# A change to a kernel

A Trainium2 kernel in Tile for eight cores. Each change is traced through the code before it is run; then its result is given, and at the end why.

## The inputs

From the reference program:

~~~python
D_MODEL = 1024
BATCH = 1
SEQ = 512
DEPTH = 1
CHUNK = 64
MIX_WIDTH = D_MODEL
HEAD_DIM = 64
ATTN_WIDTH = MIX_WIDTH // 2
RWKV_WIDTH = MIX_WIDTH - ATTN_WIDTH
ATTN_Q_HEADS = ATTN_WIDTH // HEAD_DIM
ATTN_KV_HEADS = 2
ATTN_GROUP = ATTN_Q_HEADS // ATTN_KV_HEADS
WINDOW = 128
WINDOW_CHUNKS = WINDOW // CHUNK
ROPE_THETA = 10000.0
RWKV_HEADS = RWKV_WIDTH // HEAD_DIM
RWKV_N = HEAD_DIM
D_DECAY_LORA = 32
D_AAA_LORA = 32
D_GATE_LORA = 96
D_FF = 2816
NORM_EPS = 1e-5
RWKV_GN_EPS = 64e-5
MASK_VALUE = -1e30
Q_COLS = ATTN_Q_HEADS * HEAD_DIM
KV_COLS = ATTN_KV_HEADS * HEAD_DIM
ATTN_COLS = Q_COLS + 2 * KV_COLS
RWKV_R_END = RWKV_WIDTH
RWKV_K_END = 2 * RWKV_WIDTH
RWKV_V_END = 3 * RWKV_WIDTH
RWKV_W_END = RWKV_V_END + D_DECAY_LORA
RWKV_A_END = RWKV_W_END + D_AAA_LORA
RWKV_COLS = RWKV_A_END + D_GATE_LORA
IN_COLS = ATTN_COLS + RWKV_COLS
kernel_name = "hymba_swa_sink_rwkv7_macaron"
~~~

The reference program's inputs, by name, type and shape, before any split over the cores:

~~~text
x: bfloat16 [1, 512, 1024]
ffn1_norm: bfloat16 [1024]
ffn1_w_gate: bfloat16 [1024, 2816]
ffn1_w_up: bfloat16 [1024, 2816]
ffn1_w_down: bfloat16 [2816, 1024]
mix_norm: bfloat16 [1024]
w_in: bfloat16 [1024, 2464]
attn_sinks: bfloat16 [8]
rwkv_shift_mu: bfloat16 [1696]
rwkv_w0: bfloat16 [512]
rwkv_w2: bfloat16 [32, 512]
rwkv_a0: bfloat16 [512]
rwkv_a2: bfloat16 [32, 512]
rwkv_g2: bfloat16 [96, 512]
rwkv_k_k: bfloat16 [512]
rwkv_k_a: bfloat16 [512]
rwkv_r_k: bfloat16 [8, 64]
rwkv_ln_w: bfloat16 [512]
rwkv_ln_b: bfloat16 [512]
w_out: bfloat16 [1024, 1024]
ffn2_norm: bfloat16 [1024]
ffn2_w_gate: bfloat16 [1024, 2816]
ffn2_w_up: bfloat16 [1024, 2816]
ffn2_w_down: bfloat16 [2816, 1024]
final_norm: bfloat16 [1024]
~~~

## The kernel

This version passes the check below.

~~~python
import math
from contextlib import ExitStack
import ml_dtypes
import numpy as np
import concourse.bass as bass
from concourse import mybir
BF = mybir.dt.bfloat16
F32 = mybir.dt.float32
I32 = mybir.dt.int32
ALU = mybir.AluOpType
ACTF = mybir.ActivationFunctionType
AX = ("core_a", "core_b", "hbm")
GROUPS = [list(range(8))]
D = 1024
FF = 352
MT = ((0, 128), (128, 128), (256, 96))
CDEC = 0.5 * math.exp(-0.5)
MAGIC = 1597463007.0 - 2.0**22 - 2.0**30
def input_shard_spec():
    return {
        "ffn1_w_gate": (None, AX),
        "ffn1_w_up": (None, AX),
        "ffn1_w_down": (AX, None),
        "ffn2_w_gate": (None, AX),
        "ffn2_w_up": (None, AX),
        "ffn2_w_down": (AX, None),
        "attn_sinks": (AX,),
        "rwkv_w0": (AX,),
        "rwkv_w2": (None, AX),
        "rwkv_a0": (AX,),
        "rwkv_a2": (None, AX),
        "rwkv_g2": (None, AX),
        "rwkv_k_k": (AX,),
        "rwkv_k_a": (AX,),
        "rwkv_r_k": (AX, None),
        "rwkv_ln_w": (AX,),
        "rwkv_ln_b": (AX,),
    }
def _consts():
    p = np.arange(128)
    ident = np.eye(128, dtype=np.float32)
    sel = (p[:, None] % 16 == np.arange(16)[None, :]).astype(np.float32)
    same = (p[:, None] // 64) == (p[None, :] // 64)
    strict = ((p[:, None] < p[None, :]) & same).astype(np.float32)
    incl = ((p[:, None] <= p[None, :]) & same).astype(np.float32)
    ones = np.ones((128, 128), np.float32)
    blk2 = (p[:, None] // 64 == np.arange(2)[None, :]).astype(np.float32)
    id64 = (p[:, None] % 64 == np.arange(64)[None, :]).astype(np.float32)
    cb = np.concatenate([sel, 0.25 * sel, strict, incl, ones, blk2, id64], axis=1)
    pos = np.arange(512, dtype=np.float32)
    inv = (np.float32(10000.0) ** (-np.arange(0, 64, 2, dtype=np.float32) / np.float32(64))).astype(np.float32)
    ang = (pos[:, None] * inv[None, :]).astype(np.float32)
    cos, sin = np.cos(ang), np.sin(ang)
    cos2 = np.concatenate([cos, cos], 1).T
    sin2 = np.concatenate([-sin, sin], 1).T
    cs = np.stack([cos2, sin2], 1).reshape(64, 2, 2, 2, 128).transpose(2, 3, 0, 1, 4)
    cs = cs.transpose(1, 2, 0, 3, 4).reshape(128, 512)
    smask = np.ones((128, 130), np.float32)
    smask[:, 0] = 0.0
    smask[:, 65] = 0.0
    cf = np.concatenate([cs, smask], axis=1).astype(np.float32)
    return ident.astype(ml_dtypes.bfloat16), cb.astype(ml_dtypes.bfloat16), cf
def kernel(tc, ins, outs):
    nc = tc.nc
    V, S, T, P, SY = nc.vector, nc.scalar, nc.tensor, nc.gpsimd, nc.sync
    id_np, cb_np, cf_np = _consts()
    id_d = nc.inline_tensor(id_np, name="cst_i")
    cb_d = nc.inline_tensor(cb_np, name="cst_b")
    cf_d = nc.inline_tensor(cf_np, name="cst_f")
    with tc.sbuf_pool(name="w", bufs=1) as wp, tc.sbuf_pool(name="act", bufs=2) as ap, tc.psum_pool(
        name="ps", bufs=1
    ) as pp:
        def wt(shape, dt, name, tag=None):
            return wp.tile(shape, dt, name=name, tag=tag or name)
        def st(shape, dt, name, bufs=2):
            return ap.tile(shape, dt, name=name, tag=name, bufs=bufs)
        def pmm(shape=(128, 512), dt=F32):
            return pp.tile(list(shape), dt, name="pmm", tag="mm", bufs=3)
        def psm(shape, dt=F32):
            return pp.tile(list(shape), dt, name="psm", tag="s", bufs=4)
        def pz(shape, dt=F32):
            return pp.tile(list(shape), dt, name="pz", tag="z", bufs=1)
        cb = wt([128, cb_np.shape[1]], BF, "cb")
        cf = wt([128, cf_np.shape[1]], F32, "cf")
        xt = wt([128, 4, D], BF, "xt")
        wg1, wu1 = wt([128, 8, FF], BF, "wg1"), wt([128, 8, FF], BF, "wu1")
        wd1 = wt([128, 3, D], BF, "wd1")
        xo = wt([64, D], BF, "xo")
        prm = wt([48, 128], BF, "prm")
        pr1 = wt([8, 128], BF, "pr1")
        ident = wt([128, 128], BF, "ident")
        wrkv = wt([128, 8, 3, 64], BF, "wrkv")
        wlo = wt([128, 8, 160], BF, "wlo")
        wqkv = wt([128, 8, 384], BF, "wqkv")
        lor = wt([128, 2, 128], BF, "lor")
        g2 = wt([96, 64], BF, "g2")
        lnw, lnb = wt([128, 64], BF, "lnw"), wt([128, 64], BF, "lnb")
        snk = wt([128, 1], BF, "snk")
        wout = wt([128, D], BF, "wout")
        pid = SY.partition_id()
        kvo = (pid // 4) * 64
        x3 = ins["x"][0]
        S.dma_start(out=ident[:], in_=id_d[:])
        SY.dma_start(out=xt[:, 0], in_=x3[0:128])
        S.dma_start(out=pr1[:], in_=ins["ffn1_norm"].rearrange("(a b) -> a b", b=128))
        S.dma_start(out=xt[:, 1], in_=x3[128:256])
        wg_s = ins["ffn1_w_gate"].rearrange("(o p) f -> p o f", p=128)
        wu_s = ins["ffn1_w_up"].rearrange("(o p) f -> p o f", p=128)
        for k in (0, 4):
            SY.dma_start(out=wg1[:, k : k + 4], in_=wg_s[:, k : k + 4])
            SY.dma_start(out=wu1[:, k : k + 4], in_=wu_s[:, k : k + 4])
        def load_down(dst, src):
            SY.dma_start(out=dst[:, 0:2], in_=src[0:256].rearrange("(o p) f -> p o f", p=128))
            SY.dma_start(out=dst[0:96, 2], in_=src[256:352])
        SY.dma_start(out=xt[:, 2], in_=x3[256:384])
        SY.dma_start(out=xt[:, 3], in_=x3[384:512])
        load_down(wd1, ins["ffn1_w_down"])
        SY.dma_start(out=cb[:], in_=cb_d[:])
        xv = x3.rearrange("(i t) d -> i t d", i=4)
        SY.dma_start(out=xo[:], in_=xv[:, bass.ds(pid * 16, 16)])
        w_in = ins["w_in"].rearrange("(o p) f -> p o f", p=128)
        w_r = w_in[:, :, 768:2304].rearrange("p o (j c) -> p o j c", j=3)
        SY.dma_start(out=wlo[:], in_=w_in[:, :, 2304:2464])
        for j in range(3):
            SY.dma_start(out=wrkv[:, :, j], in_=w_r[:, :, j, bass.ds(pid * 64, 64)])
        SY.dma_start(out=wqkv[:, :, 0:64], in_=w_in[:, :, bass.ds(pid * 64, 64)])
        SY.dma_start(out=wqkv[:, :, 128:192], in_=w_in[:, :, bass.ds(kvo + 512, 64)])
        SY.dma_start(out=wqkv[:, :, 256:320], in_=w_in[:, :, bass.ds(kvo + 640, 64)])
        SY.dma_start(out=cf[:], in_=cf_d[:])
        V.memset(prm[:], 0.0)
        for n, nm in enumerate(("mix_norm", "ffn2_norm", "final_norm")):
            P.dma_start(out=prm[8 * n : 8 * n + 8], in_=ins[nm].rearrange("(a b) -> a b", b=128))
        mu = ins["rwkv_shift_mu"]
        mu3 = mu[0:1536].rearrange("(a c) -> a c", a=3)
        SY.dma_start(out=prm[32:35, 0:64], in_=mu3[:, bass.ds(pid * 64, 64)])
        P.dma_start(out=prm[35:36, 0:64], in_=mu[1536:1600].unsqueeze(0))
        for n, nm in enumerate(("rwkv_w0", "rwkv_a0", "rwkv_k_k", "rwkv_k_a")):
            P.dma_start(out=prm[36 + n : 37 + n, 0:64], in_=ins[nm][:].unsqueeze(0))
        P.dma_start(out=prm[40:41, 0:64], in_=ins["rwkv_r_k"][:])
        P.dma_start(out=prm[41:42, 0:96], in_=mu[1600:1696].unsqueeze(0))
        V.memset(lor[:], 0.0)
        SY.dma_start(out=lor[0:32, 0, 0:64], in_=ins["rwkv_w2"][:])
        SY.dma_start(out=lor[32:64, 1, 0:64], in_=ins["rwkv_a2"][:])
        SY.dma_start(out=g2[:], in_=ins["rwkv_g2"][:])
        SY.dma_start(out=snk[:], in_=ins["attn_sinks"][:].partition_broadcast(128))
        SY.dma_start(out=lnw[:], in_=ins["rwkv_ln_w"][:].partition_broadcast(128))
        SY.dma_start(out=lnb[:], in_=ins["rwkv_ln_b"][:].partition_broadcast(128))
        SY.dma_start(out=wout[0:64], in_=ins["w_out"][bass.ds(pid * 64, 64)])
        SY.dma_start(out=wout[64:128], in_=ins["w_out"][bass.ds(pid * 64 + 512, 64)])
        sel1, sel4 = cb[:, 0:16], cb[:, 16:32]
        mask2 = cb[:, 32:288]
        ones = cb[:, 288:416]
        blk2 = cb[:, 416:418]
        id64 = cb[:, 418:482]
        cs = cf[:, 0:512].rearrange("p (h s t) -> p h s t", h=2, s=2)
        smask = cf[:, 512:642]
        warm = wt([128, 512], BF, "warm")
        V.memset(warm[:], 0.0)
        onesf = wt([128, 128], F32, "onesf")
        P.memset(onesf[:], 1.0)
        rc1 = wt([128, 4, D], BF, "rc1")
        rco = wt([128, 4, D], BF, "rco")
        rc2 = wt([128, 4, D], BF, "rc2")
        ha = [wt([128, 8, 8, 2, 16], BF, "ha%d" % h) for h in range(2)]
        hb = [wt([128, 8, 8, 2, 16], BF, "hb%d" % h) for h in range(2)]
        yo = [wt([128, 2, D], BF, "yo%d" % h) for h in range(2)]
        def rsqrt(x, n, scale, eps, name):
            v, y, a = st([128, n], F32, name + "v"), st([128, n], F32, name + "y"), st([128, n], F32, name + "a")
            V.tensor_scalar(
                out=v[:], in0=x, scalar1=-0.5 * scale, scalar2=-0.5 * eps, op0=ALU.mult, op1=ALU.add
            )
            V.tensor_scalar(
                out=y[:].bitcast(I32), in0=v[:].bitcast(I32), scalar1=-0.5, scalar2=MAGIC, op0=ALU.mult, op1=ALU.add
            )
            for _ in range(2):
                V.tensor_tensor(out=a[:], in0=y[:], in1=y[:], op=ALU.mult)
                V.tensor_tensor(out=a[:], in0=a[:], in1=v[:], op=ALU.mult)
                V.scalar_tensor_tensor(out=y[:], in0=a[:], scalar=1.5, in1=y[:], op0=ALU.add, op1=ALU.mult)
            return y
        with tc.collective(
            replica_groups=GROUPS,
            shared_outs=[rc1[:], rco[:], rc2[:], ha[0][:], ha[1][:], hb[0][:], hb[1][:], yo[0][:], yo[1][:]],
            sems=18,
        ) as cc:
            sems = list(cc.sems)
            def exchange(out, src, **kw):
                s = sems.pop(0)
                inc = cc.remote_dma_broadcast_einops(out, src, remote_sem=s, **kw)
                cc.wait_inc(s, inc, acquire=[out])
            pp1 = psm([128, 8], BF)
            T.transpose(pp1[:], pr1[:], ident[0:8, 0:8])
            g1 = wt([128, 8], F32, "g1")
            V.tensor_copy(g1[:], pp1[:])
            h0 = wt([128, 8, 512], BF, "h0")
            ssx = wt([128, 4], F32, "ssx")
            rx = [None, None]
            rb = [None, None]
            def x_load(i):
                pt = psm([128, 8, 128], BF)
                for k in range(8):
                    T.transpose(pt[:, k], xt[:, i, 128 * k : 128 * k + 128], ident[:])
                tk = slice(128 * i, 128 * i + 128)
                V.tensor_tensor(
                    out=h0[:, 0:5, tk],
                    in0=pt[:, 0:5],
                    in1=g1[:, 0:5].unsqueeze(2).broadcast_to([128, 5, 128]),
                    op=ALU.mult,
                )
                for k in range(5, 8):
                    S.activation(out=h0[:, k, tk], in_=pt[:, k], func=ACTF.Copy, scale=g1[:, k : k + 1])
            def x_sq(i):
                junk = st([128, D], BF, "junk", bufs=1)
                S.activation(out=junk[:], in_=xt[:, i], func=ACTF.Square, accum_out=ssx[:, i : i + 1])
            def x_norm(h):
                rx[h] = rsqrt(ssx[:, 2 * h : 2 * h + 2], 2, 1.0 / D, 1e-5, "nx")
                dg = st([128, 2, 128], F32, "dg", bufs=1)
                for i in range(2):
                    V.tensor_scalar(
                        out=dg[:, i], in0=ident[:], scalar1=rx[h][:, i : i + 1], scalar2=None, op0=ALU.mult
                    )
                prb = psm([128, 256])
                T.matmul(prb[:], lhsT=onesf[:], rhs=dg[:].rearrange("p i t -> p (i t)"), start=True, stop=True)
                rb[h] = st([128, 256], F32, "rb")
                S.copy(rb[h][:], prb[:])
            def params():
                V.tensor_copy(prm[32:41, 64:128], prm[32:41, 0:64])
                V.tensor_copy(lor[64:96, 0, 64:128], lor[0:32, 0, 0:64])
                V.tensor_copy(lor[96:128, 1, 64:128], lor[32:64, 1, 0:64])
                pps = psm([128, 48], BF)
                T.transpose(pps[:], prm[:], ident[0:48, 0:48])
                V.tensor_copy(par[:], pps[:])
                V.tensor_scalar(out=par2[:, 0:2], in0=par[:, 36:38], scalar1=0.5, scalar2=None, op0=ALU.mult)
                V.tensor_scalar(out=par2[:, 2:3], in0=par[:, 39:40], scalar1=0.5, scalar2=None, op0=ALU.mult)
                V.tensor_scalar(
                    out=par2[:, 3:4], in0=par[:, 39:40], scalar1=-1.0, scalar2=1.0, op0=ALU.mult, op1=ALU.add
                )
                V.tensor_scalar(out=par2[:, 4:5], in0=par[:, 38:39], scalar1=-0.5, scalar2=None, op0=ALU.mult)
                V.tensor_scalar(
                    out=par2[:, 5:10], in0=par[:, 32:37], scalar1=-1.0, scalar2=1.0, op0=ALU.mult, op1=ALU.add
                )
                V.tensor_scalar(
                    out=par2[:, 10:11], in0=par[:, 41:42], scalar1=-1.0, scalar2=1.0, op0=ALU.mult, op1=ALU.add
                )
                V.tensor_scalar(out=nsn[:], in0=snk[:], scalar1=-1.0, scalar2=None, op0=ALU.mult)
                V.tensor_copy(snf[:], snk[:])
                V.tensor_scalar(out=g2h[:], in0=g2[:], scalar1=0.5, scalar2=None, op0=ALU.mult)
            par, par2 = wt([128, 48], F32, "par"), wt([128, 11], F32, "par2")
            snf, nsn = wt([128, 1], F32, "snf"), wt([128, 1], F32, "nsn")
            g2h = wt([96, 64], BF, "g2h")
            gm, gf, gl = (par[:, 8 * n : 8 * n + 8] for n in range(3))
            mus = [par[:, 32 + n : 33 + n] for n in range(4)]
            mugd = par[0:96, 41:42]
            kk_p, rk_p = par[:, 38:39], par[:, 40:41]
            w0h, a0h, kah, kac, kkn = (par2[:, n : n + 1] for n in range(5))
            nus = [par2[:, 5 + n : 6 + n] for n in range(4)]
            nugd = par2[0:96, 10:11]
            xT = [wt([128, 2, 8, 32], F32, "xT%d" % n) for n in range(4)]
            def x_own():
                pxo = psm([128, 8, 64], BF)
                for k in range(8):
                    T.transpose(pxo[:, k], xo[:, 128 * k : 128 * k + 128], ident[0:64, 0:64])
                S.copy(
                    xT[0][:].rearrange("p h k c -> p k h c"),
                    pxo[:].rearrange("p k (h c) -> p k h c", h=2),
                )
            def partial(i, lhs, rhs, rc, scale=None):
                part = st([128, D], BF, "part", bufs=3)
                for n in range(2):
                    ps = pmm()
                    for j, (l, r) in enumerate(zip(lhs, rhs)):
                        T.matmul(ps[:], lhsT=l, rhs=r[:, 512 * n : 512 * n + 512], start=j == 0, stop=j == len(lhs) - 1)
                    yield 0.65
                    dst = part[:, 512 * n : 512 * n + 512]
                    if n == 0 or i % 2 == 0:
                        S.activation(out=dst, in_=ps[:], func=ACTF.Copy, scale=1.0 if scale is None else scale)
                    elif scale is None:
                        V.tensor_copy(dst, ps[:])
                    else:
                        V.tensor_scalar(out=dst, in0=ps[:], scalar1=scale, scalar2=None, op0=ALU.mult)
                exchange(rc[:, i], part[:], rearrange="R (S q) f -> S (R q) f")
            def ffn(h, rhs, wg, wu, wd, rc, norm=None):
                H = st([128, 3, 256], BF, "H")
                pss, heads = [], {}
                split = (0, 4, 8) if norm is not None and h == 0 else (0, 8)
                def gate_up(m, k0, k1):
                    o, n = MT[m]
                    for gu, w in enumerate((wg, wu)):
                        for k in range(k0, k1):
                            first = k == 0 and gu == 0
                            with ExitStack() as es:
                                if not first:
                                    es.enter_context(tc.issue_after(heads[m].ins))
                                mm = T.matmul(
                                    pss[m][:n, gu],
                                    lhsT=w[:, k, o : o + n],
                                    rhs=rhs(k),
                                    start=first,
                                    stop=k == 7,
                                    skip_group_check=True,
                                )
                            if first:
                                heads[m] = mm
                def glu(m):
                    o, n = MT[m]
                    ps = pss[m]
                    th, t = st([128, 256], F32, "th"), st([128, 256], F32, "tg")
                    gt = ps[:n, 0]
                    if norm is not None:
                        gn = st([128, 256], F32, "gn")
                        V.tensor_tensor(out=gn[:n], in0=ps[:n, 0], in1=norm[0][h][:n], op=ALU.mult)
                        gt = gn[:n]
                    S.activation(out=th[:n], in_=gt, func=ACTF.Tanh, scale=0.5)
                    V.scalar_tensor_tensor(out=t[:n], in0=th[:n], scalar=1.0, in1=gt, op0=ALU.add, op1=ALU.mult)
                    V.tensor_tensor(out=H[:n, m], in0=t[:n], in1=ps[:n, 1], op=ALU.mult)
                if len(split) == 3:
                    pss.extend(pmm([128, 2, 256]) for _ in range(3))
                    for a, b in zip(split[:-1], split[1:]):
                        if b == 8:
                            x_load(2)
                            x_load(3)
                        for m in range(3):
                            gate_up(m, a, b)
                            yield 0.86
                            if m == 2 and b == 4:
                                x_norm(0)
                            if b == 8:
                                glu(m)
                    yield "gu"
                    yield 1.7
                else:
                    for m in range(3):
                        pss.append(pmm([128, 2, 256]))
                        gate_up(m, 0, 4)
                        yield 0.86
                        gate_up(m, 4, 8)
                        yield 0.86
                        glu(m)
                for i in range(2):
                    yield from partial(
                        2 * h + i,
                        [H[:n, m, 128 * i : 128 * i + 128] for m, (o, n) in enumerate(MT)],
                        [wd[:n, m] for m, (o, n) in enumerate(MT)],
                        rc,
                        None if norm is None else norm[1][h][:, i : i + 1],
                    )
            def reduce_norm(h, rc, sel, n, gain, hdst, out_dt_name):
                ps = psm([128, 8, 2, 16])
                for i in range(2):
                    for k in range(8):
                        T.matmul(
                            ps[:, k, i], lhsT=rc[:, 2 * h + i, 128 * k : 128 * k + 128], rhs=sel, start=True, stop=True
                        )
                xn = xT[n + 1][:, h]
                V.tensor_tensor(out=xn, in0=ps[:].rearrange("p k i q -> p k (i q)"), in1=xT[n][:, h], op=ALU.add)
                sq = st([128, 8, 32], BF, "sq")
                S.activation(out=sq[:], in_=xn, func=ACTF.Square)
                xg = st([128, 8, 32], F32, "xg")
                V.tensor_tensor(out=xg[:], in0=xn, in1=gain.unsqueeze(2).broadcast_to([128, 8, 32]), op=ALU.mult)
                yield 1.2
                p2 = psm([128, 32])
                for k in range(8):
                    T.matmul(p2[:], lhsT=ones, rhs=sq[:, k], start=k == 0, stop=k == 7)
                r = rsqrt(p2[:], 32, 1.0 / D, 1e-5, "nr")
                hs = st([128, 8, 2, 16], BF, "hs")
                V.tensor_tensor(
                    out=hs[:].rearrange("p k i q -> p k (i q)"),
                    in0=xg[:],
                    in1=r[:].unsqueeze(1).broadcast_to([128, 8, 32]),
                    op=ALU.mult,
                )
                if hdst is not None:
                    exchange(hdst[:], hs[:], repeat="R p k i q -> S p R k i q")
                yield 1.6
                return hs
            St = [None]
            prev_a = [None]
            prev_g = [None]
            qk = wt([64, 2, 512], BF, "qk")
            vi = wt([128, 4, 64], BF, "vi")
            vm = wt([128, 5, 64], BF, "vm")
            zin = [wt([128, 2, 2, 64], BF, "zin%d" % h) for h in range(2)]
            bt = [wt([128, 2, 2, 64], BF, "bt%d" % h) for h in range(2)]
            kt = [wt([128, 2, 2, 64], BF, "kt%d" % h) for h in range(2)]
            lws = [wt([128, 2, 65], F32, "lws%d" % h) for h in range(2)]
            mixed = [wt([128, 2, 128], BF, "mixed%d" % h) for h in range(2)]
            def mix_init():
                for h in range(2):
                    P.memset(zin[h][:], 0.0)
                    P.memset(bt[h][:], 0.0)
                    P.memset(kt[h][:], 0.0)
                    P.memset(lws[h][:], 0.0)
                P.memset(vm[64:128, 0], 0.0)
                for a, b in ((64, 32), (96, 0), (192, 160), (224, 128)):
                    V.tensor_copy(wqkv[:, :, a : a + 32], wqkv[:, :, b : b + 32])
            def proj(h, dst, w):
                for k in range(8):
                    for i in range(2):
                        T.matmul(dst[64 * i : 64 * i + 64], lhsT=w[:, k], rhs=ha[h][:, :, k, i, :], start=k == 0, stop=k == 7)
            def mix(h):
                pr = pmm([128, 4, 128])
                mu_a = st([128, 4, 129], F32, "mu_a")
                xsh = {}
                def shift(j, nm, dt):
                    proj(h, pr[:, j], wrkv[:, :, j] if j < 3 else wlo[:, :, 0:64])
                    yield 0.5
                    S.activation(out=mu_a[:, j, 1:129], in_=pr[:, j], func=ACTF.Copy, scale=mus[j])
                    if h == 0:
                        V.memset(mu_a[0:64, j, 0:1], 0.0)
                    else:
                        V.tensor_copy(mu_a[0:64, j, 0:1], prev_a[0][64:128, j, 128:129])
                    V.tensor_copy(mu_a[64:128, j, 0:1], mu_a[0:64, j, 128:129])
                    o = st([128, 128], dt, nm)
                    V.scalar_tensor_tensor(
                        out=o[:], in0=pr[:, j], scalar=nus[j], in1=mu_a[:, j, 0:128], op0=ALU.mult, op1=ALU.add
                    )
                    return o
                wa = yield from shift(3, "wa_", BF)
                k_ = yield from shift(1, "k_", F32)
                tw = st([128, 128], BF, "tw")
                S.activation(out=tw[:], in_=wa[:], func=ACTF.Tanh)
                r_ = yield from shift(0, "r_", F32)
                v_ = yield from shift(2, "v_", BF)
                prev_a[0] = mu_a
                z = psm([128, 2, 128])
                T.matmul(z[:, 0], lhsT=lor[:, 0], rhs=tw[:], start=True, stop=True)
                T.matmul(z[:, 1], lhsT=lor[:, 1], rhs=wa[:], start=True, stop=True)
                yield 0.3
                thw, tha = st([128, 128], F32, "thw"), st([128, 128], F32, "tha")
                S.activation(out=thw[:], in_=z[:, 0], func=ACTF.Tanh, scale=0.5, bias=w0h)
                S.activation(out=tha[:], in_=z[:, 1], func=ACTF.Tanh, scale=0.5, bias=a0h)
                V.tensor_scalar(
                    out=lws[h][:, :, 1:65],
                    in0=thw[:].rearrange("p (c t) -> p c t", c=2),
                    scalar1=1.0,
                    scalar2=None,
                    op0=ALU.add,
                )
                cu = st([128, 2, 65], F32, "cu")
                V.tensor_tensor_scan(
                    out=cu[:].rearrange("p c t -> p (c t)"),
                    data0=smask,
                    data1=lws[h][:].rearrange("p c t -> p (c t)"),
                    initial=0.0,
                    op0=ALU.mult,
                    op1=ALU.add,
                )
                e_ = st([128, 2, 65], F32, "e_")
                S.activation(out=e_[:], in_=cu[:], func=ACTF.Exp, scale=-CDEC)
                ei = st([128, 128], F32, "ei")
                S.activation(
                    out=ei[:].rearrange("p (c t) -> p c t", c=2), in_=cu[:, :, 1:65], func=ACTF.Exp, scale=CDEC
                )
                pc = e_[:, :, 64:65]
                pg = pmm([128, 256])
                for k in range(8):
                    T.matmul(
                        pg[0:96],
                        lhsT=wlo[:, k, 64:160],
                        rhs=ha[h][:, :, k].rearrange("p R i q -> p i R q"),
                        start=k == 0,
                        stop=k == 7,
                    )
                mu_g = st([96, 257], F32, "mu_g")
                S.activation(out=mu_g[:, 1:257], in_=pg[0:96], func=ACTF.Copy, scale=mugd)
                if h == 0:
                    V.memset(mu_g[:, 0:1], 0.0)
                else:
                    V.tensor_copy(mu_g[:, 0:1], prev_g[0][:, 256:257])
                prev_g[0] = mu_g
                gd = st([96, 256], F32, "gd")
                V.scalar_tensor_tensor(
                    out=gd[:], in0=pg[0:96], scalar=nugd, in1=mu_g[:, 0:256], op0=ALU.mult, op1=ALU.add
                )
                sg = st([96, 256], BF, "sg")
                S.activation(out=sg[:], in_=gd[:], func=ACTF.Tanh, scale=0.5)
                yield 1.2
                def ch(t):
                    return t.rearrange("p (c t) -> p c t", c=2)
                ar = st([128, 2, 128], BF, "ar")
                bk = st([128, 2, 128], BF, "bk")
                bkd = st([128, 2, 128], BF, "bkd")
                sqk = st([128, 128], BF, "sqk")
                kc = st([128, 128], F32, "kc")
                S.activation(out=sqk[:], in_=k_[:], func=ACTF.Square, scale=kk_p)
                S.activation(out=kc[:], in_=k_[:], func=ACTF.Copy, scale=kac)
                q1, k2 = st([128, 128], F32, "q1"), st([128, 128], F32, "k2")
                V.scalar_tensor_tensor(out=q1[:], in0=tha[:], scalar=1.0, in1=k_[:], op0=ALU.add, op1=ALU.mult)
                V.scalar_tensor_tensor(out=k2[:], in0=q1[:], scalar=kah, in1=kc[:], op0=ALU.mult, op1=ALU.add)
                V.scalar_tensor_tensor(
                    out=ch(ar[:, 0]), in0=ch(k_[:]), scalar=kk_p, in1=e_[:, :, 0:64], op0=ALU.mult, op1=ALU.mult
                )
                V.tensor_tensor(out=ch(ar[:, 1]), in0=ch(r_[:]), in1=e_[:, :, 1:65], op=ALU.mult)
                V.scalar_tensor_tensor(out=bk[:, 0], in0=q1[:], scalar=kkn, in1=ei[:], op0=ALU.mult, op1=ALU.mult)
                V.tensor_tensor(out=bk[:, 1], in0=k2[:], in1=ei[:], op=ALU.mult)
                rk = st([128, 128], BF, "rk")
                V.scalar_tensor_tensor(out=rk[:], in0=r_[:], scalar=rk_p, in1=k2[:], op0=ALU.mult, op1=ALU.mult)
                V.tensor_tensor(
                    out=bkd[:].rearrange("p j (c t) -> p j c t", c=2),
                    in0=bk[:].rearrange("p j (c t) -> p j c t", c=2),
                    in1=pc.unsqueeze(1).broadcast_to([128, 2, 2, 64]),
                    op=ALU.mult,
                )
                yield 2.5
                pss = psm([128, 4])
                T.matmul(pss[:, 0:2], lhsT=sqk[:], rhs=blk2, start=True, stop=True)
                T.matmul(pss[:, 2:4], lhsT=rk[:], rhs=blk2, start=True, stop=True)
                inv, bon = st([128, 2], F32, "inv"), st([128, 2], F32, "bon")
                V.tensor_scalar(out=inv[:], in0=pss[:, 0:2], scalar1=1e-24, scalar2=None, op0=ALU.max)
                V.reciprocal(inv[:], inv[:])
                V.tensor_copy(bon[:], pss[:, 2:4])
                yield 0.2
                gbs = []
                gk = st([128, 2, 2, 128], BF, "gk")
                for i in range(2):
                    b = slice(64 * i, 64 * i + 64)
                    pgm = psm([128, 256])
                    T.matmul(pgm[:], lhsT=bk[b, 0], rhs=ar[b].rearrange("p a t -> p (a t)"), start=True, stop=True)
                    gb_ = st([128, 2, 128], BF, "gb%d" % i)
                    V.scalar_tensor_tensor(
                        out=gb_[:].rearrange("p a t -> p (a t)"),
                        in0=pgm[:],
                        scalar=inv[:, i : i + 1],
                        in1=mask2,
                        op0=ALU.mult,
                        op1=ALU.mult,
                    )
                    gbs.append(gb_)
                yield 0.6
                for i in range(2):
                    pgk = psm([128, 256])
                    b = slice(64 * i, 64 * i + 64)
                    T.matmul(pgk[:], lhsT=bk[b, 1], rhs=ar[b].rearrange("p a t -> p (a t)"), start=True, stop=True)
                    V.tensor_tensor(
                        out=gk[:, i].rearrange("p a t -> p (a t)"), in0=pgk[:], in1=mask2, op=ALU.mult
                    )
                yield 0.6
                ptk = psm([128, 4, 128], BF)
                for j, src in enumerate((ar[:, 0], v_[:], bkd[:, 0], bkd[:, 1])):
                    T.transpose(ptk[:, j], src, ident[:])
                vt = st([128, 2, 64], BF, "vt")
                S.copy(zin[h][:, :, 0], ptk[:, 0].rearrange("p (i c) -> p i c", i=2))
                S.copy(vt[:], ptk[:, 1].rearrange("p (i c) -> p i c", i=2))
                for c in range(2):
                    cs_ = slice(64 * c, 64 * c + 64)
                    V.tensor_tensor(
                        out=bt[h][cs_, :, c],
                        in0=ptk[cs_, 2].rearrange("p (i c) -> p i c", i=2),
                        in1=inv[cs_].unsqueeze(2).broadcast_to([64, 2, 64]),
                        op=ALU.mult,
                    )
                    S.copy(kt[h][cs_, :, c], ptk[cs_, 3].rearrange("p (i c) -> p i c", i=2))
                yield 0.6
                plt = psm([128, 2, 128], BF)
                for i in range(2):
                    T.transpose(plt[:, i], gbs[i][:, 0], ident[:])
                lt = st([128, 2, 128], BF, "lt")
                S.copy(lt[:], plt[:])
                lp = [(lt[:, i], gbs[i][:, 0]) for i in range(2)]
                zp = pz([128, 2, 128])
                T.matmul(
                    zp[:].rearrange("p i c -> p (i c)"),
                    lhsT=ident[:],
                    rhs=zin[h][:].rearrange("p i a c -> p (i a c)"),
                    start=True,
                    stop=False,
                    skip_group_check=True,
                )
                for i in range(2):
                    T.matmul(
                        zp[:, i, 64:128], lhsT=gk[:, i, 0], rhs=vt[:, i], start=False, stop=False, skip_group_check=True
                    )
                for lv in range(6):
                    nlp = []
                    if lv < 5:
                        for i in range(2):
                            pl = psm([128, 2, 128])
                            T.matmul(pl[:, 1], lhsT=lp[i][0], rhs=lp[i][1], start=True, stop=True)
                            if lv < 4:
                                T.matmul(pl[:, 0], lhsT=lp[i][1], rhs=lp[i][0], start=True, stop=True)
                            nl = st([128, 2, 128], BF, "lp%d" % i)
                            lo = 0 if lv < 4 else 1
                            S.copy(nl[:, lo:2], pl[:, lo:2])
                            nlp.append((nl[:, 0], nl[:, 1]))
                    zb = st([128, 2, 128], BF, "zb")
                    V.tensor_copy(zb[:], zp[:])
                    for i in range(2):
                        T.matmul(
                            zp[:, i], lhsT=lp[i][1], rhs=zb[:, i], start=False, stop=lv == 5, skip_group_check=True
                        )
                    lp = nlp
                    yield 0.9
                zf = st([128, 2, 2, 64], BF, "zf")
                V.tensor_copy(zf[:].rearrange("p i a c -> p i (a c)"), zp[:])
                yield 0.6
                pm1 = psm([128, 2, 64])
                for c in range(2):
                    for i in range(2):
                        T.matmul(
                            pm1[64 * i : 64 * i + 64, c], lhsT=zf[:, i, 0], rhs=bt[h][:, i, c], start=True, stop=True
                        )
                m1 = st([128, 2, 64], BF, "m1")
                for c in range(2):
                    V.scalar_tensor_tensor(
                        out=m1[:, c], in0=id64, scalar=pc[:, c], in1=pm1[:, c], op0=ALU.mult, op1=ALU.add
                    )
                pq = psm([128, 128])
                for i in range(2):
                    ib = slice(64 * i, 64 * i + 64)
                    T.matmul(pq[ib], lhsT=zf[:, i, 0], rhs=gbs[i][:, 1], start=True, stop=False)
                    T.matmul(pq[ib], lhsT=ident[:, ib], rhs=ar[:, 1], start=False, stop=True)
                qt = st([128, 128], BF, "qt")
                S.copy(qt[:], pq[:])
                yield 0.6
                states = []
                s_in = St[0]
                for n in range(4):
                    i, c = n // 2, n % 2
                    ib = slice(64 * i, 64 * i + 64)
                    ob = slice(64, 128) if n in (1, 2) else slice(0, 64)
                    states.append(s_in)
                    if h == 1 and n == 3:
                        break
                    pst = psm([128, 64])
                    T.matmul(pst[ob], lhsT=bt[h][:, i, c], rhs=zf[:, i, 1], start=True, stop=False)
                    T.matmul(pst[ob], lhsT=kt[h][:, i, c], rhs=vt[:, i], start=False, stop=s_in is None)
                    if s_in is not None:
                        T.matmul(pst[ob], lhsT=m1[ib, c], rhs=s_in[ib], start=False, stop=True)
                    s_out = st([128, 64], BF, "St", bufs=6)
                    V.tensor_copy(s_out[ob], pst[ob])
                    s_in = s_out
                    yield 0.6
                St[0] = s_in
                pgg = psm([128, 2, 64])
                for i in range(2):
                    T.matmul(pgg[:, i], lhsT=sg[:, 128 * i : 128 * i + 128], rhs=g2h[:], start=True, stop=False)
                    T.matmul(pgg[:, i], lhsT=ones[0:96], rhs=g2h[:], start=False, stop=True)
                gg = st([128, 2, 64], F32, "gg")
                S.copy(gg[:], pgg[:])
                t2 = st([128, 2, 64], F32, "t2")
                P.tensor_tensor(out=t2[:], in0=vt[:], in1=bon[:].unsqueeze(2).broadcast_to([128, 2, 64]), op=ALU.mult)
                P.tensor_tensor(out=t2[:], in0=t2[:], in1=lnb[:].unsqueeze(1).broadcast_to([128, 2, 64]), op=ALU.add)
                mv, yn = st([128, 2, 2], F32, "mv"), st([128, 2, 64], F32, "yn")
                pys = []
                for i in range(2):
                    ib = slice(64 * i, 64 * i + 64)
                    py = psm([128, 64])
                    pys.append(py)
                    T.matmul(py[:], lhsT=gbs[i][:, 1], rhs=zf[:, i, 1], start=True, stop=False, skip_group_check=True)
                    T.matmul(py[:], lhsT=gk[:, i, 1], rhs=vt[:, i], start=False, stop=False, skip_group_check=True)
                    for c in range(2):
                        s_c = states[2 * i + c]
                        if s_c is not None:
                            T.matmul(
                                py[64 * c : 64 * c + 64],
                                lhsT=qt[ib, 64 * c : 64 * c + 64],
                                rhs=s_c[ib],
                                start=False,
                                stop=True,
                                skip_group_check=True,
                            )
                    yield 0.3
                    bs = st([128, 6], F32, "bs")
                    V.bn_stats(bs[:], py[:])
                    V.bn_aggr(mv[:, i], bs[:])
                rs = rsqrt(mv[:, :, 1], 2, 1.0, 64e-5, "gn")
                for i in range(2):
                    V.tensor_scalar(
                        out=yn[:, i],
                        in0=pys[i][:],
                        scalar1=mv[:, i, 0:1],
                        scalar2=rs[:, i : i + 1],
                        op0=ALU.subtract,
                        op1=ALU.mult,
                    )
                V.tensor_tensor(
                    out=yn[:], in0=yn[:], in1=lnw[:].unsqueeze(1).broadcast_to([128, 2, 64]), op=ALU.mult
                )
                V.tensor_tensor(out=yn[:], in0=yn[:], in1=t2[:], op=ALU.add)
                V.tensor_tensor(out=mixed[h][:, :, 64:128], in0=yn[:], in1=gg[:], op=ALU.mult)
                yield 3.5
            def attn(h):
                pq = pmm([128, 2, 2, 128])
                for a in range(2):
                    for s in range(2):
                        o = 128 * a + 64 * s
                        proj(h, pq[:, a, s], wqkv[:, :, o : o + 64])
                        yield 0.5
                pv = psm([128, 128])
                proj(h, pv[:], wqkv[:, :, 256:320])
                yield 0.5
                vT = st([128, 128], BF, "vT")
                S.copy(vT[:], pv[:])
                ro = st([128, 2, 2, 128], BF, "ro")
                V.tensor_tensor(
                    out=ro[:], in0=pq[:], in1=cs[:, h].unsqueeze(1).broadcast_to([128, 2, 2, 128]), op=ALU.mult
                )
                yield 0.6
                pvt = psm([128, 2, 64], BF)
                T.transpose(pvt[:].rearrange("p i c -> p (i c)"), vT[:], ident[:])
                S.copy(vi[:, 2 * h : 2 * h + 2], pvt[:])
                S.copy(vm[0:64, 2 * h : 2 * h + 2], pvt[0:64])
                S.copy(vm[64:128, 2 * h + 1 : 2 * h + 3], pvt[64:128])
                yield 0.6
                pqk = psm([128, 2, 2, 128])
                for a in range(2):
                    for i in range(2):
                        for s in range(2):
                            T.matmul(
                                pqk[0:64, a, i],
                                lhsT=ident[:, 64 * i : 64 * i + 64],
                                rhs=ro[:, a, s],
                                start=s == 0,
                                stop=s == 1,
                            )
                S.copy(
                    qk[:, :, 256 * h : 256 * h + 256].rearrange("p a (i t) -> p a i t", i=2), pqk[0:64]
                )
                for i in range(2):
                    yield 0.7
                    it = 2 * h + i
                    psc = psm([128, 128])
                    o = 128 * it
                    T.matmul(psc[0:64, 0:64], lhsT=qk[:, 0, o : o + 64], rhs=qk[:, 1, o : o + 64], start=True, stop=True)
                    if it > 0:
                        T.matmul(
                            psc[0:64, 64:128], lhsT=qk[:, 0, o : o + 64], rhs=qk[:, 1, o - 64 : o], start=True, stop=True
                        )
                    else:
                        V.memset(psc[0:64, 64:128], -1e30)
                    T.matmul(
                        psc[64:128, :], lhsT=qk[:, 0, o + 64 : o + 128], rhs=qk[:, 1, o : o + 128], start=True, stop=True
                    )
                    mx, nm = st([128, 1], F32, "mx"), st([128, 1], F32, "nm")
                    V.reduce_max(out=mx[:], in_=psc[:], axis=mybir.AxisListType.X)
                    V.tensor_scalar(out=nm[:], in0=mx[:], scalar1=-0.125, scalar2=nsn[:], op0=ALU.mult, op1=ALU.min)
                    pe, den, es = st([128, 128], BF, "pe"), st([128, 1], F32, "den"), st([128, 1], F32, "es")
                    S.activation(out=pe[:], in_=psc[:], func=ACTF.Exp, scale=0.125, bias=nm[:], accum_out=den[:])
                    S.activation(out=es[:], in_=snf[:], func=ACTF.Exp, bias=nm[:])
                    V.tensor_tensor(out=den[:], in0=den[:], in1=es[:], op=ALU.add)
                    V.reciprocal(den[:], den[:])
                    yield 1.4
                    ppt = psm([128, 128], BF)
                    T.transpose(ppt[:], pe[:], ident[:])
                    pT = st([128, 128], BF, "pT")
                    S.copy(pT[:], ppt[:])
                    yield 0.5
                    po = psm([128, 64])
                    T.matmul(po[0:64], lhsT=pT[:, 0:64], rhs=vm[:, it], start=True, stop=True)
                    T.matmul(po[64:128], lhsT=pT[:, 64:128], rhs=vi[:, it], start=True, stop=True)
                    V.tensor_scalar(
                        out=mixed[h][:, i, 0:64], in0=po[:], scalar1=den[:], scalar2=None, op0=ALU.mult
                    )
            def w_out(h):
                for i in range(2):
                    pm = psm([128, 128], BF)
                    T.transpose(pm[:], mixed[h][:, i], ident[:])
                    yield 0.3
                    mt = st([128, 128], BF, "mt")
                    S.copy(mt[:], pm[:])
                    yield from partial(2 * h + i, [mt[:]], [wout[:]], rco)
            def final(h):
                hs = yield from reduce_norm(h, rc2, sel4, 2, gl, None, "y")
                pf = psm([32, 1024], BF)
                for k in range(8):
                    T.transpose(pf[:, 128 * k : 128 * k + 128], hs[:, k].rearrange("p i q -> p (i q)"), ident[:])
                ys = st([32, D], BF, "ys")
                S.copy(ys[:, 0:512], pf[:, 0:512])
                V.tensor_copy(ys[:, 512:1024], pf[:, 512:1024])
                exchange(yo[h][:], ys[:], repeat="R (i q) f -> S (R q) i f", sizes={"i": 2, "q": 16})
                for i in range(2):
                    SY.dma_start(out=outs[0][0][256 * h + 128 * i : 256 * h + 128 * i + 128], in_=yo[h][:, i])
            def r0(h):
                return lambda k: h0[:, k, 256 * h : 256 * h + 256]
            def r2(h):
                return lambda k: hb[h][:, :, k].rearrange("p R i q -> p i R q")
            def setup():
                x_sq(2)
                x_sq(3)
                x_norm(1)
                x_own()
                yield 0.1
                params()
                mix_init()
                yield 0.1
            def load2():
                SY.dma_start(out=wg2[:], in_=ins["ffn2_w_gate"].rearrange("(o p) f -> p o f", p=128))
                load_down(wd2, ins["ffn2_w_down"])
                SY.dma_start(out=wu2[:], in_=ins["ffn2_w_up"].rearrange("(o p) f -> p o f", p=128))
                yield 0.1
            def run(jobs):
                end, clock, live = {}, {}, {}
                todo = dict(jobs)
                while todo or live:
                    for name in list(todo):
                        deps, make = todo[name]
                        if all(d in end for d, _ in deps):
                            clock[name] = max([end[d] + w for d, w in deps], default=0.0)
                            live[name] = make()
                            del todo[name]
                    name = min(live, key=lambda n: clock[n])
                    try:
                        dt = next(live[name])
                        if isinstance(dt, str):
                            end[name + dt] = clock[name]
                        else:
                            clock[name] += dt
                    except StopIteration:
                        end[name] = clock[name]
                        del live[name]
            for i in range(14):
                pw = pmm()
                T.matmul(pw[:], lhsT=warm[:, 0:128], rhs=warm[:], start=True, stop=True)
            x_load(0)
            x_load(1)
            x_sq(0)
            x_sq(1)
            jobs = {
                "f10": ((), lambda: ffn(0, r0(0), wg1, wu1, wd1, rc1, (rb, rx))),
                "setup": ((("f10gu", 0.0),), setup),
                "f11": ((("f10gu", 0.1),), lambda: ffn(1, r0(1), wg1, wu1, wd1, rc1, (rb, rx))),
                "n0": ((("f10", 1.6),), lambda: reduce_norm(0, rc1, sel4, 0, gm, ha[0], "a")),
                "load2": ((("f11", 0.0),), load2),
                "m0": ((("n0", 0.8), ("f11", 0.0)), lambda: mix(0)),
                "t0": ((("n0", 3.0), ("f11", 2.0)), lambda: attn(0)),
                "n1": ((("f11", 2.2),), lambda: reduce_norm(1, rc1, sel4, 0, gm, ha[1], "a")),
                "m1": ((("n1", 1.5),), lambda: mix(1)),
                "t1": ((("n1", 3.5), ("t0", 0.0)), lambda: attn(1)),
                "o0": ((("m0", 0.0), ("t0", 0.0)), lambda: w_out(0)),
                "b0": ((("o0", 2.0),), lambda: reduce_norm(0, rco, sel1, 1, gf, hb[0], "b")),
                "o1": ((("m1", 0.0), ("t1", 0.0)), lambda: w_out(1)),
                "b1": ((("o1", 2.0),), lambda: reduce_norm(1, rco, sel1, 1, gf, hb[1], "b")),
                "f20": ((("b0", 1.0),), lambda: ffn(0, r2(0), wg2, wu2, wd2, rc2)),
                "f21": ((("b1", 1.0), ("f20", 0.0)), lambda: ffn(1, r2(1), wg2, wu2, wd2, rc2)),
                "y0": ((("f20", 2.0),), lambda: final(0)),
                "y1": ((("f21", 2.0),), lambda: final(1)),
            }
            wd2 = wt([128, 3, D], BF, "wd2", "xt")
            wg2 = wt([128, 8, FF], BF, "wg2")
            wu2 = wt([128, 8, FF], BF, "wu2")
            with tc.manual_schedule(engines={mybir.EngineType.PE}):
                run(jobs)
~~~

## The check

Each version is built for the chip and then run in the instruction-level simulator with its race detector on. The run must end, and the outputs must be finite and agree with the reference within bounds. A version can fail by a data race, a semaphore race, a deadlock, NaN or inf, wrong values, a read of memory that it has not written, or a refusal by the build. The simulator fills memory that was never written with NaN and refuses most reads of bytes that still belong to an earlier tile. Tile gives a tile its slot at its first write; tiles of one tag take their slots in the order in which the code first writes them, while other ready work may be reordered; a deadlock over slots is found when the kernel is built.

## Change 1, to the kernel above

~~~diff
--- before.py
+++ after.py
@@ -271,14 +271,14 @@
                         T.matmul(ps[:], lhsT=l, rhs=r[:, 512 * n : 512 * n + 512], start=j == 0, stop=j == len(lhs) - 1)
                     yield 0.65
                     dst = part[:, 512 * n : 512 * n + 512]
-                    if n == 0 or i % 2 == 0:
+                    if n == 0 or i % 2 == 0 or scale is not None:
                         S.activation(out=dst, in_=ps[:], func=ACTF.Copy, scale=1.0 if scale is None else scale)
                     elif scale is None:
                         V.tensor_copy(dst, ps[:])
                     else:
                         V.tensor_scalar(out=dst, in0=ps[:], scalar1=scale, scalar2=None, op0=ALU.mult)
                 exchange(rc[:, i], part[:], rearrange="R (S q) f -> S (R q) f")
-            def ffn(h, rhs, wg, wu, wd, rc, norm=None):
+            def ffn(h, rhs, wg, wu, wd, rc, norm=None, wait=None):
                 H = st([128, 3, 256], BF, "H")
                 pss, heads = [], {}
                 split = (0, 4, 8) if norm is not None and h == 0 else (0, 8)
@@ -322,7 +322,11 @@
                             gate_up(m, a, b)
                             yield 0.86
                             if m == 2 and b == 4:
+                                x_sq(2)
+                                x_sq(3)
                                 x_norm(0)
+                                x_norm(1)
+                                x_own()
                             if b == 8:
                                 glu(m)
                     yield "gu"
@@ -335,6 +339,10 @@
                         gate_up(m, 4, 8)
                         yield 0.86
                         glu(m)
+                        yield "m%d" % m
+                        if m == 0 and wait is not None:
+                            yield (wait,)
+                    yield 0.9
                 for i in range(2):
                     yield from partial(
                         2 * h + i,
@@ -391,7 +399,7 @@
                     P.memset(lws[h][:], 0.0)
                 P.memset(vm[64:128, 0], 0.0)
                 for a, b in ((64, 32), (96, 0), (192, 160), (224, 128)):
-                    V.tensor_copy(wqkv[:, :, a : a + 32], wqkv[:, :, b : b + 32])
+                    P.tensor_copy(wqkv[:, :, a : a + 32], wqkv[:, :, b : b + 32])
             def proj(h, dst, w):
                 for k in range(8):
                     for i in range(2):
@@ -774,11 +782,6 @@
             def r2(h):
                 return lambda k: hb[h][:, :, k].rearrange("p R i q -> p i R q")
             def setup():
-                x_sq(2)
-                x_sq(3)
-                x_norm(1)
-                x_own()
-                yield 0.1
                 params()
                 mix_init()
                 yield 0.1
@@ -788,7 +791,7 @@
                 SY.dma_start(out=wu2[:], in_=ins["ffn2_w_up"].rearrange("(o p) f -> p o f", p=128))
                 yield 0.1
             def run(jobs):
-                end, clock, live = {}, {}, {}
+                end, clock, live, hold = {}, {}, {}, {}
                 todo = dict(jobs)
                 while todo or live:
                     for name in list(todo):
@@ -797,17 +800,22 @@
                             clock[name] = max([end[d] + w for d, w in deps], default=0.0)
                             live[name] = make()
                             del todo[name]
-                    name = min(live, key=lambda n: clock[n])
+                    name = min((n for n in live if hold.get(n) is None or hold[n] in end), key=lambda n: clock[n])
+                    if hold.get(name) is not None:
+                        clock[name] = max(clock[name], end[hold.pop(name)])
+                        continue
                     try:
                         dt = next(live[name])
-                        if isinstance(dt, str):
+                        if isinstance(dt, tuple):
+                            hold[name] = dt[0]
+                        elif isinstance(dt, str):
                             end[name + dt] = clock[name]
                         else:
                             clock[name] += dt
                     except StopIteration:
                         end[name] = clock[name]
                         del live[name]
-            for i in range(14):
+            for i in range(6):
                 pw = pmm()
                 T.matmul(pw[:], lhsT=warm[:, 0:128], rhs=warm[:], start=True, stop=True)
             x_load(0)
@@ -816,9 +824,9 @@
             x_sq(1)
             jobs = {
                 "f10": ((), lambda: ffn(0, r0(0), wg1, wu1, wd1, rc1, (rb, rx))),
-                "setup": ((("f10gu", 0.0),), setup),
-                "f11": ((("f10gu", 0.1),), lambda: ffn(1, r0(1), wg1, wu1, wd1, rc1, (rb, rx))),
-                "n0": ((("f10", 1.6),), lambda: reduce_norm(0, rc1, sel4, 0, gm, ha[0], "a")),
+                "setup": ((("f10", 0.2),), setup),
+                "f11": ((("f10gu", 0.0),), lambda: ffn(1, r0(1), wg1, wu1, wd1, rc1, (rb, rx), "f10")),
+                "n0": ((("f10", 1.6), ("setup", 0.0)), lambda: reduce_norm(0, rc1, sel4, 0, gm, ha[0], "a")),
                 "load2": ((("f11", 0.0),), load2),
                 "m0": ((("n0", 0.8), ("f11", 0.0)), lambda: mix(0)),
                 "t0": ((("n0", 3.0), ("f11", 2.0)), lambda: attn(0)),
~~~

### Trace

1. The diff, hunk by hunk.
 - `partial`: for a non-None `scale`, both halves of `part` are evacuated by `S.activation`.
 - `ffn` gains `wait`.
 - f10, at `m == 2 and b == 4`: `x_sq(2)`, `x_sq(3)`, `x_norm(1)` and `x_own()` join `x_norm(0)`. This touches `ssx`, `junk`, tags `nx*`, `dg`, `rb`, PSUM tag "s" and `xT[0]`.
 - The else branch of `ffn` yields `"m%d"`, optionally `(wait,)`, and finally 0.9.
 - `mix_init`: four `wqkv` copies move to GpSimd.
 - `setup` loses four calls and a yield.
 - `run` gets `hold`.
 - Warm-up matmuls go from 14 to 6.
 - `setup` now starts after f10, f11 holds on "f10", and n0 also depends on setup.

2. `partial`. With `scale=norm[1][h][:, i : i + 1]`, a [128,1] F32 operand, the call is `S.activation(out=dst, in_=ps[:], func=ACTF.Copy, scale=...)`. The Trainium skill's ScalarE page allows a [128,1] pointer scale and a PSUM input. For i=1, n=0 writes columns 0:512 and n=1 writes 512:1024, so all 1024 columns of `part` have a writer before `exchange` reads them. The `V.tensor_scalar` arm is now dead. For `scale=None` the branches are as before. Values are the same product, so this closes.

3. The moved block: who writes each input first? `x_sq(2)` reads `xt[:, 2]`, loaded by `SY.dma_start(out=xt[:, 2], in_=x3[256:384])` and traced far above. It writes `ssx[:, 2:3]`, and `x_sq(3)` writes column 3. `x_norm(1)` reads `ssx[:, 2:4]`, so both columns are written first in program order. `junk` has one slot and its only accessors are ScalarE writes, so its turns follow one another.

4. Slots in the two norms. `dg` has bufs=1: `x_norm(0)` writes it, the `prb` matmul reads it, and `x_norm(1)` then needs that slot. PE is in written order under `manual_schedule`, and the first `prb` matmul stands before the second, so the release never needs a later PE instruction. `nxy` and `rb` have two bufs, and exactly two tiles of each are created (h=0, h=1). So `rx[0]` and `rb[0]` stay live through f10 without being displaced by `rx[1]` and `rb[1]`.

5. PSUM tag "s", four slots. First writes run: pp1, pt(0), pt(1), prb(0), prb(1), pxo, pt(2), pt(3). The fifth, prb(1), takes pp1's slot, freed by the copy to `g1`. pxo takes pt(0)'s, pt(2) takes pt(1)'s, and pt(3) takes prb(0)'s, freed by `S.copy(rb[h][:], prb[:])`. Each release depends only on earlier PE work plus ScalarE or VectorE. `pxo` is 8*64*2 = 1024 bytes, inside a bank.

6. Can PE hang in `x_own` because `xo` arrives late? `SY.dma_start(out=xo[:], ...)` goes to a fresh tile and needs nothing from PE; the SY loads before it are fresh too. PE may stall there, but it does not cycle. `xT[0]` is then written well before n0 reads `xT[n]`.

7. Bank sharing while f10's gate/up groups are open: three "mm" banks hold partial sums between k=3 and k=4. The new matmul and transposes write "s" tiles, which are other banks. The zero region of a `first_mm` matmul is one 2 KiB bank on this chip, by the Trainium skill's PSUM page, so the open sums keep their bits.

8. `run` by hand, with T = the clock at "f10gu". f10 then yields 1.7 and stands at T+1.7. f11 enters at T: its first two yields take it to T+1.72, between which f10 resumes at T+1.7 and issues its first partial, moving to T+2.35. f11 does `glu(0)`, yields "m0" (recorded as `end["f11m0"]`), and next yields `("f10",)`, giving `hold["f11"]="f10"`. The `min` filter now skips f11, while f10 is live, so the generator is not empty. When f10 ends, `end["f10"]` exists; f11 passes the filter, its clock becomes the maximum, `hold.pop` clears the entry and `continue` returns to the loop. Without an entry, `hold.get` is None and `next` runs. No other job yields a tuple, since `wait` defaults to None. The key `"f11m0"` collides with no job name.

9. "mm" slots, three, across this interleaving. f10's three groups hold slots 0,1,2. f11's m=0 tile needs slot 0, freed by f10's `glu(0)`, traced earlier. f10's partial tiles then take slots 1 and 2, freed by `glu(1)` and `glu(2)`; the third takes slot 0 after f11's `glu(0)`, which needs only completed matmuls and `rb[1]`. `rb[1]` is now set before "gu", ahead of f11's start. Is there a cycle? Every wait of a PE write points at DVE/ACT readers whose own PE inputs stand earlier, so none exists. The f20 and f21 runs of the same branch only gain schedule numbers.

10. `H` has two slots: f10's, and f11's first written in `glu(0)` while f10's is still being read. Two tiles, two slots. f20's `H` comes after f10's last reader. `part` with three slots is recycled after its remote send, in the same order as before.

11. Later `setup`: `par` must be written before `gm` is read. n0 lists `("setup", 0.0)`, so its trace follows `V.tensor_copy(par[:], pps[:])`. n1 lists only f11 +2.2. Setup enters at f10+0.2 and ends one 0.1 yield later; f11 after its hold still has four 0.86 yields, 0.9 and four 0.65, so setup has the smaller clock long before.

12. GpSimd copies of `wqkv`. Operands are SBUF bf16 [128,8,32], which that engine may access. (a,b) = (64,32), (96,0), (192,160), (224,128): sources 32:64, 0:32, 160:192, 128:160 never overlap destinations 64:128 and 192:256. Could the eight cores read stale bytes across partitions? Each copy keeps its partitions. The DMA writer before and PE reader after are tracked as tile accesses.

13. Smaller matters. `wd2` shares tag "xt"; its first write in `load2` comes after f11, and all `xt` readers (`x_load`, `x_sq`) are now traced no later than f10. Six warm-up tiles rotate three slots on PE alone. Exchanges still number 4+2+4+2+4+2 = 18, matching `sems=18`, in one Python order common to all cores.

14. Weighing: no suspicion ends in a fault. The riskiest new access is n0's read of `gm` after `setup` moved behind f10, closed by `("f10", 1.6), ("setup", 0.0)`. Next is f11's held bank, closed by `glu(0)` standing before `yield (wait,)`. The forecast is that the version runs to its end with unchanged values.

Verdict before the run: it passes the check (chance of passing: 90 in 100).

### Result

The version passed the check.

## Why change 1 passed

A near version read memory that it had not written, or went out of bounds:

~~~text
concourse.bass_interp.WorkerFailure: Worker process crashed during simulation: 2 (exit code 1), 3 (exit code 1), 4 (exit code 1), 5 (exit code 1), 6 (exit code 1), 7 (exit code 1), 8 (exit code 1)
Worker 2 raised RuntimeError: Attempt to read data for sbuf tensor par_189 (id: 39) accessed memory that's uninitialized
(The other workers' errors are in this exception's `raised`, and on stderr.)
~~~

From that version to this one:

~~~diff
--- before.py
+++ after.py
@@ -825,7 +825,7 @@
             jobs = {
                 "f10": ((), lambda: ffn(0, r0(0), wg1, wu1, wd1, rc1, (rb, rx))),
-                "setup": ((("f11m1", 0.0),), setup),
+                "setup": ((("f10", 0.2),), setup),
                 "f11": ((("f10gu", 0.0),), lambda: ffn(1, r0(1), wg1, wu1, wd1, rc1, (rb, rx), "f10")),
-                "n0": ((("f10", 1.6),), lambda: reduce_norm(0, rc1, sel4, 0, gm, ha[0], "a")),
+                "n0": ((("f10", 1.6), ("setup", 0.0)), lambda: reduce_norm(0, rc1, sel4, 0, gm, ha[0], "a")),
                 "load2": ((("f11", 0.0),), load2),
                 "m0": ((("n0", 0.8), ("f11", 0.0)), lambda: mix(0)),
~~~

The risk is the order in which `run` traces jobs. `n0` reads `gm`, a slice of `par`, in `reduce_norm`. The only writer of `par` is `V.tensor_copy(par[:], pps[:])` in `params()`, called from `setup`. Tile orders a read after writes already traced, so the writer must be traced first.

In the near version `setup` waited for `"f11m1"` and `n0` only for f10 plus 1.6. f11 holds on `"f10"` after its m=0 group, so it reaches `"m1"` two 0.86 yields later, at f10's end plus 1.72, since the hold sets its clock to f10's end. That is later than 1.6, so `n0` is traced before `setup`. The read of `par` then had no earlier write, and the simulator reported `par_189` uninitialized.

Here `("setup", 0.0)` among `n0`'s dependencies keeps `n0` out of `live` until `end["setup"]` exists, whatever the clocks say. No cycle follows: `setup` needs only f10, and f10 does not wait for f11. `m0`, which reads `par` and `par2` in `mix`, follows through `n0`. `n1`, and `m1` after it, do not depend on `setup`, but f11's remaining yields and 2.2 put them far later. The rule comes from the code and the message.

On a chip. No chip run of this version is shown, and a pass in the simulator leaves that open.

The trace in hindsight. Step 11 decided it, and step 14 named the same read and line. Step 8 is false at "its first two yields take it to T+1.72, between which f10 resumes at T+1.7": the second 0.86 is yielded after `gate_up(0, 4, 8)`, so f11 stands at 1.72 when f10 resumes at 1.7, and `glu(0)` comes after f10's first partial group. The pass settles the PSUM slot doubt for the build and the simulator.

To carry over. When a change moves a job that writes shared parameters in a clock-driven trace order, check that each first reader depends on that job by name, rather than on a time offset that happens to be later.
